# A change to a kernel

A Trainium2 kernel in raw Bass. Each change is traced through the code before it is run; then its result is given, and at the end why.

## The inputs

From the reference program:

~~~python
D_MODEL = 1024
BATCH = 1
SEQ = 512
DEPTH = 1
MEM_LEN = 256
HEAD_DIM = 64
CONV_CH = D_MODEL // 4
ATTN_HEADS = (3 * D_MODEL // 4) // HEAD_DIM
ATTN_WIDTH = ATTN_HEADS * HEAD_DIM
MIX_WIDTH = CONV_CH + ATTN_WIDTH
IN_WIDTH = 2 * CONV_CH + 3 * ATTN_WIDTH
CONV_KERNEL = 31
DILATED_BRANCHES = ((128, 1), (512, 4), (2048, 16))
ROPE_THETA = 10000.0
MEM_HEADS = 4
MEM_HEAD_DIM = D_MODEL // MEM_HEADS
N_GROUPS = 4
EXPERTS_PER_GROUP = 8
N_EXPERTS = N_GROUPS * EXPERTS_PER_GROUP
TOP_K = 2
EXPERT_FF = D_MODEL // 2
DISPATCH_BLOCK = 256
NORM_EPS = 1e-6
LN_EPS = 1e-5
N_HEADS_ATTN = 8
D_ATTN = N_HEADS_ATTN * HEAD_DIM
Q_BLOCK = 128
D_SSM = D_MODEL // 2
SSM_GROUP = 16
N_SSM_GROUPS = D_SSM // SSM_GROUP
SSM_STATE = 64
DT_MIN = 1e-3
DT_MAX = 1e-1
N_EXPERT_GROUPS = 4
N_EXPERTS_2 = N_EXPERT_GROUPS * EXPERTS_PER_GROUP
D_EXPERT = D_MODEL // 4
D_IN_PROJ = 3 * D_ATTN + N_HEADS_ATTN + D_SSM + 2 * D_MODEL
EPS = 1e-6
NEG_INF = -1e30
_drawn_inputs = setup_inputs
def setup_inputs(seed=0):
    out = dict(first_inputs(seed))
    for name, value in second_inputs(seed + 1).items():
        if name != "x":
            out[name + "_2"] = value
    return out
def setup_inputs(seed=0):
    import zlib
    import numpy as np
    out = dict(_drawn_inputs(seed))
    spreads = {}
    factors = {'xattn_norm_g': 4.065,
     'mem_norm_g': 3.891,
     'b_router': 5.224,
     'norm_mix_g_2': 3.472,
     'q_norm_g_2': 8.0,
     'k_norm_g_2': 6.496,
     'ssm_A_re_2': 64.0,
     'ssm_B_re_2': 3.155,
     'ssm_B_im_2': 3.254,
     'b_router_group_2': 28.421,
     'b_router_expert_2': 17.942,
     'b_group': 3.398,
     'norm_ffn_g_2': 5.241}
    for name, (base, spread) in spreads.items():
        noise = np.random.default_rng([zlib.crc32(name.encode()), seed]).standard_normal(out[name].shape)
        drawn = base * np.exp(spread * noise) if base else spread * noise
        out[name] = __import__('jax').numpy.asarray(drawn.astype(out[name].dtype))
    for name, factor in factors.items():
        out[name] = (out[name] * factor).astype(out[name].dtype)
    return out
~~~

## The kernel

This version passes the check below. Parts that the changes do not touch are left out, as marked.

~~~python
import math
from contextlib import ExitStack
import numpy as np
import concourse.bass as bass
from concourse import mybir
P = 128
F32 = mybir.dt.float32
I32 = mybir.dt.int32
ACT = mybir.ActivationFunctionType
ALU = mybir.AluOpType
AX = mybir.AxisListType.X
D = 1024
SEQ = 512
T = SEQ // P
KD = D // P
# ... lines 16 to 23 left out
NE = 32
# ... lines 25 to 27 left out
NOV = 16
NPAIR = NE // 2 + NOV // 2
FF1 = 512
FF2 = 256
H2 = 8
SS = 16
NU = 4
CH = 64
STEPS = SEQ // CH
PAIR = 512
# ... lines 38 to 43 stand in the diff
TWO_PI = 2 * math.pi
ROUND = 1.5 * 2.0 ** 23
COLS = {}
_n = 0
for _name, _w in [
    ("mix_g", KD), ("xattn_g", KD), ("mem_g", KD), ("moe_g", KD), ("conv_out_g", 2), ("attn_out_g", 6),
    ("dw_b", 2), ("dw_w", 2 * TAPS), ("mix2_g", KD), ("ffn2_g", KD), ("qn_g", 1), ("kn_g", 1),
    ("ssm_d", NU), ("a_re", SS), ("a_im", SS), ("log_dt", SS), ("forget_b", 1),
# ... lines 52 to 70 left out
def shared_semaphores():
    shared = {}
# ... lines 73 to 83 left out
        for what, n in names:
# ... lines 85 to 96 left out
        for what in ("scores", "masked", "probs", "turned", "pT", "rden", "pv", "out"):
# ... lines 98 to 108 left out
    for family, tags in (("sum", (("g1", 24), ("m4", 12), ("r3", 8), ("q5", 8), ("r5", 8), ("u", 4), ("glu", 4),
                                  ("fox", 12), ("mx", 32), ("r8", 8))),
                         ("out", (("g1", 24), ("m4", 12), ("fox", 12)))):
        base = 0
        for tag, n in tags:
            shared[f"{tag}_{family}"] = (f"dense_{family}", base)
            base += n
    for what, n in (("gexp", 2), ("gshift", 1), ("hmid", 16 * T), ("logits", T), ("onehot", T), ("ranks", T + 1),
                    ("slots", 3), ("table", 2), ("xinit", 16 * T), ("egate", 1), ("gtab", 1), ("gslot", 1)):
        shared[f"{what}9"] = (f"{what}6", n)
    shared["wr9_in"] = ("wr6_in", 16)
    for g in range(NG):
        shared[f"yadd9_{g}"] = (f"yadd6_{g}", 16 * EG)
    for what, family, first, n in (("lt", "sp_exp", 3, T), ("lsum", "k_done", 4, T), ("rowtok", "sp_ang", 1, 1),
# ... lines 123 to 135 stand in the diff
    return shared
SHARED = shared_semaphores()
def recycled_semaphores():
    names = [f"over6_{what}" for what in ("turned", "xready", "up_0", "up_1", "upsum", "silu", "hready", "hturned",
# ... lines 140 to 149 stand in the diff
RECYCLED = recycled_semaphores()
def build(nc, a, out):
    es = ExitStack()
    with es:
        def sb(name, shape, dt=F32):
            return es.enter_context(nc.sbuf_tensor(name, shape, dt))
        sems = {}
        def S(name):
            name = RECYCLED.get(name, name)
            name = SHARED.get(name, (name, 0))[0]
            if name not in sems:
                sems[name] = es.enter_context(nc.semaphore(name))
            return sems[name]
        def since(name):
            return SHARED.get(name, (name, 0))[1]
        ps = es.enter_context(nc.psum_tensor("ps", [P, 8, 512], F32))
        ring = sb("ring", [P, EXPERT_RING, KD * 512])
        spare = ring[:, RING:EXPERT_RING, :].rearrange("p a n -> p (a n)")
        kept = sb("kept", [P, 3 * T * D])
# ... lines 169 to 240 left out
        place = {}
# ... lines 242 to 248 left out
        def weight(nm):
            _, _, slot, kt, w, _ = place[nm]
            return ring[:, slot, 0:kt * w].rearrange("p (k n) -> p k n", k=kt)
        def arrived(pe, nm):
            part, _, slot, _, _, count = place[nm]
            pe.wait_ge(S(f"w_landed{int(part)}_{slot}"), since(f"w_landed{int(part)}_{slot}") + count)
        def place_of(nm):
            return ring[:, place[nm][2], :]
        def load_part(sp, part):
            for i, (nm, w, c0, c1) in enumerate(chunks):
                if (i >= n_first) != part:
                    continue
                _, j, slot, _, _, _ = place[nm]
                if j >= RING:
                    sp.wait_ge(S(f"w_used{int(part)}"), since(f"w_used{int(part)}") + j - RING + 1)
                if i == 1:
                    for dst, src in ((posi[:, :], a["positions"].unsqueeze(0).to_broadcast([P, SEQ])),
                                     (rows[:, :], a["rows"].to_broadcast([P, NROW])), (mask1[:, :], a["mask1"]),
                                     (tri[:, :], a["tri"]), (tokid[:, :], a["tokid"])):
                        sp.dma_start(dst, src).then_inc(S("par_in"), 16)
# ... lines 269 to 287 left out
        def norm_act(tag, src, width, tiles, dst, gain, at=0, eps=EPS):
# ... lines 289 to 293 left out
        def transposed_act(tag, dst, gain, n=KD):
# ... lines 295 to 297 left out
        def norm_dve(tag, src, width, tiles, mid, dst, gain, at=0, eps=EPS):
# ... lines 299 to 307 left out
        def transposed_dve(tag, dst, gain, n=KD):
# ... lines 309 to 311 left out
        def norm_pool(tag, tiles, at=0):
# ... lines 313 to 332 left out
        k1 = A1.take(6, SEQ)
# ... lines 334 to 362 left out
        def stage1_pe(pe):
# ... lines 364 to 372 left out
            for g in range(16 + 2):
                if g < 16:
# ... lines 375 to 381 left out
                    wv = weight(f"in{f // 4}")
# ... lines 383 to 387 left out
                        pe.sem_inc(S("w_used0"), 1)
# ... lines 389 to 408 left out
                pe.sem_inc(S("w_used0"), 1)
# ... lines 410 to 480 left out
            dve.sem_inc(S("halves_set"), 1)
# ... lines 482 to 577 left out
        def stage1_pool(pool):
# ... lines 579 to 584 left out
            for f in range(12):
# ... lines 586 to 589 left out
                dst = q1[:, f, :] if f < 6 else k1[:, f - 6, :]
# ... lines 591 to 788 left out
                pe.sem_inc(S("w_used0"), 1)
# ... lines 790 to 799 left out
                pe.sem_inc(S("w_used0"), 1)
# ... lines 801 to 852 left out
        def s5_scalars_dve(dve):
# ... lines 854 to 859 left out
            dve.sem_inc(S("sp_ra"), 1)
# ... lines 861 to 875 left out
            turn = junk[:, :].rearrange("p (s n) -> p s n", n=CH)
# ... lines 877 to 891 left out
            dve.sem_inc(S("tab_sin"), 1)
# ... lines 893 to 923 left out
            dve.sem_inc(S("sp_done"), 1)
# ... lines 925 to 1005 left out
                pool.sem_inc(S("g_ready"), 1)
# ... lines 1007 to 1041 left out
            dve.tensor_copy(KS[:, q, 32:256], ps[:, 7, 32:256]).then_inc(S("ks_ready"), 1)
# ... lines 1043 to 1056 left out
                pe.sem_inc(S("w_used0"), 1)
# ... lines 1058 to 1121 left out
                    dve.tensor_reduce(nmax[:, i:i + 1], ps[:, i % 2, 0:MEM], AX, ALU.min).then_inc(S("x5_max"), 1)
# ... lines 1123 to 1135 left out
        blk_e = sb("blk_e", [1, NOV + 2], I32)
# ... lines 1137 to 1140 left out
        hmid = nc.dram_tensor("hmid", [SEQ, D], F32).ap()
# ... lines 1142 to 1150 left out
        both = RT[:, 1024:1152].rearrange("p (t e) -> p t e", t=T)
# ... lines 1152 to 1157 left out
        def resnorm_pe(r, n, src, names, part, m=None):
            def turn(t):
                if t >= 2:
                    pe.wait_ge(S(f"{n}_hd"), since(f"{n}_hd") + t - 1)
                    pe.wait_ge(S(f"{n}_ha"), since(f"{n}_ha") + t - 1)
                if t == 3:
                    keep_busy(2, 2)
                pe.wait_ge(S(f"{n}_xn"), since(f"{n}_xn") + t + 1)
                pe.wait_ge(S(f"{n}_xa"), since(f"{n}_xa") + t + 1)
                turn_rows(t).then_inc(S(f"{n}_turned"), 1)
            def logits(t):
# ... lines 1169 to 1240 left out
        def resnorm_act(r, n, gain, m=None):
# ... lines 1242 to 1284 left out
        def resnorm_dve(r, n, gain, m=None):
# ... lines 1286 to 1400 left out
        def gates_pe(m):
            pe = nc.tensor
            pe.wait_ge(S(f"egate{m}"), since(f"egate{m}") + 1)
            for t in range(T):
                for c in range(2):
                    for h in range(2):
                        last = nc.tensor.matmul(ps[64 * h:64 * h + 64, 7, 0:NE], A64[:, t, c, :], egate[:, 2 * t + c, :],
                                                start=t == 0 and c == 0, stop=t == 3 and c == 1)
            last.then_inc(S(f"gtab{m}"), 1)
# ... lines 1410 to 1420 left out
        over = hl(RT, 1024, NE, SEQ // SLOT - 1)
# ... lines 1422 to 1427 left out
        def late_dve(m, piece):
# ... lines 1429 to 1519 left out
        xg = work[:, 0:4 * D].rearrange("p (a n) -> p a n", a=4)
        xTb = work[:, 4 * D:6 * D].rearrange("p (a k s) -> p a k s", a=2, k=KD)
        yb = work[:, 6 * D:8 * D].rearrange("p (a n) -> p a n", a=4)
        gb = work[:, 8 * D:8 * D + 512].rearrange("p (a n) -> p a n", a=2)
        hb = work[:, 8 * D + 512:9 * D].rearrange("p (a n) -> p a n", a=2)
        hTb = work[:, 9 * D:9 * D + 512].rearrange("p (a c s) -> p a c s", a=2, c=2)
        turned_x = ps[:, 2:4, :].rearrange("p a (b s) -> p (a b) s", s=P)
        def expert(o):
# ... lines 1528 to 1549 stand in the diff
            for k in range(KD):
# ... lines 1551 to 1562 stand in the diff
            for c in range(ff // 2 // P):
                last = nc.tensor.transpose(ps[:, bank, c * P:c * P + P], by_chunk(h, ff)[:, c, :], ident[:, :])
            return last
        def down_matmuls(bank, hT_, down, ff):
            nch = ff // 2 // P
            for i in range(2 * nch):
                for hf in range(2):
                    last = nc.tensor.matmul(ps[64 * hf:64 * hf + 64, bank, :],
                                            hT_[:, i % nch, 64 * (i // nch):64 * (i // nch) + 64],
# ... lines 1572 to 1579 stand in the diff
                if j:
                    n("xready", j)
                turn_tile(xg[:, j % 4, :]).then_inc(S(f"xturned{m}"), 1)
            pe.sem_inc(S(f"over{m}_upsum"), 2)
# ... lines 1584 to 1649 stand in the diff
            def take_x(j):
                n("xturned", j + 1)
                if j >= 2:
                    n("up", 2 * j - 2)
                dve.tensor_tensor(xTb[:, j % 2, :, :], turned_x,
                                  cols[:, g0:g0 + KD].unsqueeze(2).to_broadcast([P, KD, P]), ALU.mult
                                  ).then_inc(S(f"xready{m}"), 1)
# ... lines 1657 to 1682 stand in the diff
            def gather(j):
                if j >= 4:
                    pool.wait_ge(S(f"xturned{m}"), since(f"xturned{m}") + j - 3)
                pool.indirect_dma_start(out=xg[:, j % 4, :], out_offset=None, in_=hmid,
                                        in_offset=bass.IndirectOffsetOnAxis(ap=rowtok[:, j:j + 1], axis=0),
                                        bounds_check=SEQ - 1, oob_is_err=False).then_inc(S(f"xg{m}_{j % 4}"), 16)
# ... lines 1689 to 1691 left out
            for e in range(NE):
                pool.wait_ge(S(f"yready{m}"), since(f"yready{m}") + e + 1)
                if e >= NG:
                    pool.wait_ge(S(f"yadd{m}_{e % NG}"), since(f"yadd{m}_{e % NG}") + 16 * (e // NG))
                add_rows(pool, m, rowdst[:, expert(e):expert(e) + 1], yb[:, e % 4, :]).then_inc(S(f"yadd{m}_{e % NG}"), 16)
# ... lines 1697 to 1704 left out
        def added(pool, m):
            for g in range(NG):
                pool.wait_ge(S(f"yadd{m}_{g}"), since(f"yadd{m}_{g}") + 16 * EG)
        def add_rows(pool, m, rows_, src):
            return pool.indirect_dma_start(out=by_half(acc(m)), out_offset=bass.IndirectOffsetOnAxis(ap=rows_, axis=0),
                                           in_=src, in_offset=None, bounds_check=2 * SEQ - 1, oob_is_err=False,
                                           compute_op=ALU.add)
        def over_gather(pool, m, tokens):
# ... lines 1713 to 1764 stand in the diff
            n("xready", NE // 2)
            with pe.Fori(0, NOV // 2) as i:
                if m == 6:
                    keep_busy(2, 1)
                with pe.If(i < pairs):
                    pe.wait_ge(S(f"over{m}_x"), i * 16 + 16)
# ... lines 1771 to 1781 stand in the diff
                        pe.wait_ge(S(f"over{m}_hready"), b + 1)
                        turn_h(4 + p, hb[:, p, 0:ff // 2], ff).then_inc(S(f"over{m}_hturned"), 1)
                        n("yready", NE - 1 + p)
# ... lines 1785 to 1791 stand in the diff
            hw = ff // 2
            act.wait_ge(S(f"planned{m}"), since(f"planned{m}") + 1)
            pairs = act.value_load(n_blk[0:1, 0:1], min_val=0, max_val=NOV // 2)
            n = lambda what, v: act.wait_ge(S(f"{what}{m}"), since(f"{what}{m}") + v)
            act.sem_inc(S(f"over{m}_yready"), 2)
            with act.Fori(0, NOV // 2) as i:
                with act.If(i < pairs):
                    for p in range(2):
                        b = i * 2 + p
                        n("hready", NE - 1 + p)
                        act.wait_ge(S(f"over{m}_upsum"), b + 3)
                        nc.scalar.activation(gb[:, p, 0:hw], ps[:, p, 0:hw], ACT.Silu).then_inc(S(f"over{m}_silu"), 1)
                    act.wait_ge(S(f"over{m}_tokcol"), i * 3 + 3)
                    for p in range(2):
                        b = i * 2 + p
                        act.wait_ge(S(f"yadd{m}_{p}"), since(f"yadd{m}_{p}") + 16 * EG)
                        act.wait_ge(S(f"over{m}_ysum"), b + 3)
# ... lines 1809 to 1812 left out
        def over_dve(dve, m, ff, gain):
            hw = ff // 2
# ... lines 1815 to 1817 left out
            n = lambda what, v: dve.wait_ge(S(f"{what}{m}"), since(f"{what}{m}") + v)
            with dve.Fori(0, NOV // 2) as i:
                with dve.If(i < pairs):
                    n("up", NE - 2)
                    dve.wait_ge(S(f"over{m}_turned"), i + 1)
                    dve.wait_ge(S(f"over{m}_upsum"), i * 2 + 2)
# ... lines 1824 to 1826 left out
                    for p in range(2):
# ... lines 1828 to 1830 left out
                        dve.tensor_tensor(hb[:, p, 0:hw], gb[:, p, 0:hw], ps[:, p, hw:ff], ALU.mult).then_inc(
                            S(f"over{m}_hready"), 1)
                    for p in range(2):
                        b = i * 2 + p
                        n("ysum", NE - 1 + p)
                        dve.wait_ge(S(f"over{m}_ysum"), b + 1)
                        dve.wait_ge(S(f"over{m}_hturned"), b + 1)
                        dve.tensor_copy(hTb[:, p, 0:hw // P, :],
                                        ps[:, 4 + p, 0:hw].rearrange("p (c s) -> p c s", s=P)).then_inc(
                            S(f"over{m}_hTready"), 1)
            end_stage("dve", dve)
        def over_pool(pool, m):
            pairs = pool.value_load(n_blk[0:1, 0:1], min_val=0, max_val=NOV // 2)
            pool.sem_inc(S(f"over{m}_added"), 1)
            with pool.Fori(0, NOV // 2) as i:
                with pool.If(i < pairs):
# ... lines 1847 to 1850 left out
                    nc.gpsimd.tensor_copy(tokcol[:, 0:1], rowtok[:, bass.ds(i + (NE // 2 + 1), 1)]).then_inc(
                        S(f"over{m}_tokcol"), 1)
                    nc.gpsimd.tensor_copy(tokcol[:, 2:4], rowdst[:, bass.ds(i * 2 + NE, 2)]).then_inc(
                        S(f"over{m}_tokcol"), 1)
                    nc.gpsimd.tensor_copy(gcol[:, :], gslot[:, bass.ds(i * 2 + NE, 2)]).then_inc(
# ... lines 1856 to 1858 left out
                    pool.wait_ge(S(f"over{m}_turned"), i + 1)
# ... lines 1860 to 1872 left out
            pool.wait_ge(S(f"over{m}_store"), pairs * 32 + 16)
# ... lines 1874 to 1899 stand in the diff
            spare[:, at:at + int(np.prod(shape))])
        wk_ = lambda at, *shape: (lambda v: v if len(shape) == 1 else v.rearrange("p (a b) -> p a b", a=shape[0]))(
            work[:, at:at + int(np.prod(shape))])
        xn_flat = xn[:, :, :].rearrange("p t n -> p (t n)")
        xf_ = lambda at, *shape: (lambda v: v if len(shape) == 1 else v.rearrange("p (a b) -> p a b", a=shape[0]))(
            xn_flat[:, at:at + int(np.prod(shape))])
# ... lines 1906 to 1929 left out
        def entry_act(act):
# ... lines 1931 to 1935 left out
            def scale(t):
                act.wait_ge(S("n7_rstd"), since("n7_rstd") + t + 1)
                nc.scalar.activation(xn[:, t, 512:D], x[:, t, 512:D], ACT.Identity, scale=qn(t)).then_inc(S("n7_xa"), 1)
# ... lines 1939 to 1952 left out
        def entry_dve(dve):
# ... lines 1954 to 1958 left out
            def variances(t):
                w1, w2 = st[:, 8 + 2 * t:9 + 2 * t], st[:, 9 + 2 * t:10 + 2 * t]
# ... lines 1961 to 1964 left out
                dve.tensor_scalar(w2, st[:, 4 + t:5 + t], 1.0 / D, st[:, 16 + t:17 + t], ALU.mult, ALU.add).then_inc(
# ... lines 1966 to 1993 left out
        def s5_pe(pe):
# ... lines 1995 to 2005 left out
            pe.sem_inc(S("w_used1"), 1)
# ... lines 2007 to 2015 left out
            for hf in range(2):
# ... lines 2017 to 2026 left out
                pe.sem_inc(S("w_used1"), 1)
# ... lines 2028 to 2047 left out
                pe.sem_inc(S("w_used1"), 2)
# ... lines 2049 to 2075 left out
        def s5_turned_u(eng, b):
            dst = Ut[:, 4 * b:4 * b + 4, :, :].rearrange("p i q n -> p (i q n)")
# ... lines 2078 to 2081 left out
        def s5_dve(dve):
# ... lines 2083 to 2099 left out
            for hf in range(2):
# ... lines 2101 to 2124 left out
                dst = lambda c: Xs[:, c, 8 * hf:8 * hf + 8, 1:CH]
# ... lines 2126 to 2145 left out
        def gelu_tanh(act, hf):
# ... lines 2147 to 2163 left out
                dve.tensor_tensor(t_, t_, y, ALU.mult).then_inc(S("gelu_in"), 1)
                dve.wait_ge(S("gelu_tanh"), hf + 1)
                L(dve.scalar_tensor_tensor(t_, t_, 1.0, y, ALU.add, ALU.mult))
                dve.tensor_scalar(of_half(gl_a, hf), t_, 0.5, None, ALU.mult).then_inc(S("gelu"), 1)
# ... lines 2168 to 2170 left out
                dve.tensor_tensor(ysT[:, f, :], gl_a[:, f, :], gl_t[:, f, :], ALU.mult).then_inc(S("glu_done"), 1)
# ... lines 2172 to 2187 left out
        def fox_in_pe(pe):
            def tokens(c, nm, t):
                g = 4 * c + t
                bank = g if g < 8 else g - 4
# ... lines 2192 to 2197 left out
            def turn(part):
                pe.wait_ge(S("fox_qn"), 4 * (part + 1))
                for i in range(4 * part, 4 * part + 4):
                    if part:
                        eng = "dve" if i % 2 else "act"
                        pe.wait_ge(S(f"fox_placed_{eng}"), (i - 4) // 2 + 1)
                    for t in range(T):
                        last = nc.tensor.transpose(ps[:, i % 4, t * P:t * P + P],
                                                   qk[:, part * T + t, (i % 4) * P:(i % 4) * P + P], ident[:, :])
                    last.then_inc(S("fox_turned"), 1)
# ... lines 2208 to 2213 left out
                    pe.sem_inc(S("w_used1"), 1)
# ... lines 2215 to 2220 left out
                    pe.sem_inc(S("w_used1"), 1)
# ... lines 2222 to 2232 left out
                    pe.sem_inc(S("w_used1"), 1)
# ... lines 2234 to 2263 left out
        def fox_place(eng, i):
            dst = q2[:, i, :] if i < 4 else k2[:, i - 4, :]
# ... lines 2266 to 2270 left out
        def fox_in_dve(dve):
            def L(i):
                link("dve", dve, i)
            def normed(part):
                dve.wait_ge(S("fox_rstd"), part + 1)
                dve.wait_ge(S("fox_out"), since("fox_out") + 4 * (part + 1))
                for g in range(4 * part, 4 * part + 4):
                    v = qk[:, g, :].rearrange("p (h d) -> p h d", d=64)
                    dve.tensor_tensor(v, v, qstat[:, 128 + g * 8:136 + g * 8].unsqueeze(2).to_broadcast([P, 8, 64]),
                                      ALU.mult).then_inc(S("fox_qn"), 1)
# ... lines 2281 to 2332 left out
                        pe.sem_inc(S("w_used1"), 1)
# ... lines 2334 to 2371 left out
        def fox_pool(pool):
            def build(hp, m):
                nc.gpsimd.tensor_tensor(bias2(hp, m).rearrange("p (t n) -> p t n", t=T),
                                        Fb[:, 2 * hp + m, :].rearrange("p (t n) -> p t n", t=T),
                                        causal.unsqueeze(1).to_broadcast([P, T, P]), ALU.add).then_inc(S("f2_bias"), 1)
            pool.wait_ge(S("F_in"), 16)
            pool.wait_ge(S("causal_in"), 16)
            pool.wait_ge(S("glu_done"), NU)
# ... lines 2380 to 2382 left out
            for hp in range(H2 // 2):
                for k in range(8):
                    i, t, m = 8 * hp + k, k // 2, k % 2
                    pool.wait_ge(S("f2_masked"), since("f2_masked") + i + 1)
                    if t < T - 1:
                        nc.gpsimd.tensor_copy(bias2(hp, m)[:, t * P:t * P + P], Fb[:, 2 * hp + m, t * P:t * P + P]
                                              ).then_inc(S("f2_bias"), 1)
# ... lines 2390 to 2392 left out
                    if k and by_pool(j):
                        n = (j % 8 // 2 + 1) * P
                        pool.wait_ge(S("f2_rden"), since("f2_rden") + j + 1)
                        nc.gpsimd.tensor_scalar(prf(j)[:, 0:n], prf(j)[:, 0:n], rden[:, j:j + 1], None, ALU.mult
                                                ).then_inc(S("f2_norm_pool"), 1)
        def fox_dve(dve):
            for i in range(N2 + 8):
                if i < N2:
# ... lines 2401 to 2403 left out
                    dve.wait_ge(S("f2_bias"), bias_count(i))
# ... lines 2405 to 2452 left out
        def mix2_pe(pe):
            for c in range(2):
                for b, (nm, src, kt) in enumerate((("ga", hT, KD), ("gs", hT, KD), ("pa", oT, 4), ("ps", ysT, 4))):
                    if c == 0 and b == 1:
                        pe.wait_ge(S("f2_out"), since("f2_out") + H2 // 2)
                    if c == 0 and b == 2:
                        pe.wait_ge(S("glu_done"), NU)
# ... lines 2460 to 2462 left out
                    for i in range(4):
# ... lines 2464 to 2469 left out
                        if i == 0 and (c or b):
                            pe.wait_ge(S("mx_sum"), since("mx_sum") + 16 * c + 4 * b)
                            pe.sem_inc(S("w_used1"), 1)
            pe.wait_ge(S("mx_sum"), since("mx_sum") + 32)
            pe.sem_inc(S("w_used1"), 1)
# ... lines 2475 to 2502 left out
        @block.sync
        def _(sp):
# ... lines 2505 to 2514 stand in the diff
            for b in range(2):
                sp.wait_ge(S(f"g_out{b}"), 16 * SS // 2)
# ... lines 2517 to 2524 stand in the diff
            stage1_pe(pe)
            pe.wait_ge(S("par_in"), 16 * 5)
            attn1_pe(pe)
            mem_pe(pe)
            resnorm_pe("r3", "n5", lambda k: hT[:, k, :], ["w_out0", "w_out1"], 0)
# ... lines 2530 to 2537 stand in the diff
            entry_pe(pe)
            s5_pe(pe)
            glu_pe(pe)
            fox_in_pe(pe)
            fox_pe(pe)
# ... lines 2543 to 2550 stand in the diff
            act.dma_start(memx, a["mem"][0].rearrange("(t p) n -> p t n", p=P)).then_inc(S("mem_in"), 16)
            attn1_act(act)
            mem_act(act)
# ... lines 2554 to 2560 stand in the diff
            glu_act(act)
            fox_in_act(act)
# ... lines 2563 to 2569 stand in the diff
            stage1_dve(dve)
            attn1_dve(dve)
            mem_dve(dve)
            resnorm_dve("r3", "n5", "xattn_g")
# ... lines 2574 to 2580 stand in the diff
            glu_dve(dve)
            fox_in_dve(dve)
            fox_dve(dve)
# ... lines 2584 to 2590 stand in the diff
            stage1_pool(pool)
# ... lines 2592 to 2687 left out
~~~

## The check

Each version is built for the chip and then run in the instruction-level simulator with its race detector on. The run must end, and the outputs must be finite and agree with the reference within bounds. A version can fail by a data race, a semaphore race, a deadlock, NaN or inf, wrong values, a read of memory that it has not written, or a refusal by the build. The simulator fills memory that was never written with NaN and refuses most reads of bytes that still belong to an earlier tile. The race detector takes semaphore waits and drains, with what follows from them, as order. Queue order serves between TensorE's matmuls and transposes, except in the row-tile case below; on another engine it does not order a compute instruction's write after an earlier compute instruction's read, whatever the distance. It also counts as data races, when nothing orders them, two engines on one PSUM bank and 32-partition quadrant, reads included; two matmuls from different row tiles of one tiling mode into one bank and quadrant; and two Pool instructions in which different Q7 cores both read or both write the same 16 partitions, the cores being counted from each operand's start partition. A wait on an engine's compute instruction covers its earlier compute instructions. Most reads of SBUF or PSUM bytes last written under another tensor's name are refused, padding included.

## Change 1, to the kernel above

~~~diff
--- before.py
+++ after.py
@@ -38,6 +38,8 @@
 RING = 4
 EXPERT_RING = 6
 WORK = 12288
+PLACES1 = 9
+PLACES2 = 18
 EPS = 1e-6
 LN_EPS = 1e-5
 BIG = 1e30
@@ -123,13 +125,13 @@
                                    ("planned", "sp_tab", 1, 1)):
         shared[f"{what}6"] = (family, first)
         shared[f"{what}9"] = (family, first + n)
-    for what, n in (("up", NE), ("silu", NE), ("hready", NE), ("hturned", NE), ("hTready", NE), ("ysum", NE),
+    for what, n in (("upa", NE), ("up", NE), ("silu", NE), ("hready", NE), ("hturned", NE), ("hTready", NE), ("ysum", NE),
                     ("yready", NE), ("xturned", NE // 2), ("xready", NE // 2)):
         shared[f"{what}9"] = (f"{what}6", n)
     for q in range(4):
         shared[f"xg9_{q}"] = (f"xg6_{q}", 16 * NE // 2 // 4)
-    for i in range(6):
-        shared[f"w9_{i}"] = (f"w6_{i}", (16 if i % 2 else 32) * len(range(i // 2, NE, 3)))
+    for i in range(PLACES1):
+        shared[f"w9_{i}"] = (f"w6_{i}", 16 * len(range(i, 3 * NE, PLACES1)))
     for slot in range(RING):
         shared[f"w_landed1_{slot}"] = (f"w_landed0_{slot}", 16 * 16 // RING)
     shared["w_used1"] = ("w_used0", 16)
@@ -140,10 +142,12 @@
                                           "hTready", "down_0", "down_1", "ysum", "yready", "tokcol", "added")]
     taken = {name.replace("over6", "over9"): name for name in names}
     later = ("u_out", "f_out", "u_turned", "ut_act", "ut_dve", "v_sum", "s5_rot", "x_ready", "y_sum", "yst_out", "yt_sum",
-             "x_zero", "ysT_out", "glu_done", "fox_qn", "fox_placed_act", "fox_placed_dve", "f2_norm", "f2_bias", "f2_norm_pool", "w9_6", "w9_7", "w9_8", "w9_9", "w9_10", "w9_11")
+             "x_zero", "ysT_out", "glu_done", "fox_qn", "fox_placed_act", "fox_placed_dve", "f2_norm", "f2_bias", "f2_norm_pool",
+             "gelu", "gelu_in", "gelu_tanh") + tuple(f"w9_{i}" for i in range(PLACES1, PLACES2))
     earlier = ("raw_ready", "rot_c_ready", "swapped", "swap_used", "rotated", "conv_tap", "conv_turned", "conv_done",
                "ctok_in", "ln_done", "ln_sig", "angles", "ln_var", "ln_rstd", "sines", "perm_in", "zeros", "zeroed",
-               "halves_set", "a1_norm_act", "id_in", "mem_in", "sp_ra", "sp_sin", "x5_max", "x5_norm")
+               "halves_set", "a1_norm_act", "id_in", "mem_in", "sp_ra", "sp_sin", "x5_max", "x5_norm",
+               "g_ready", "gt_turned", "gt_out", "hq_in", "ks_ready", "bc_in")
     assert len(later) == len(earlier)
     taken.update(zip(later, earlier))
     return taken
@@ -1528,22 +1532,34 @@
             return o % NG * EG + o // NG
         def step(eng):
             eng.sem_inc(S("steps"), 1)
-        def expert_views(ff, places, e):
-            place = e % places
-            if places == 3 and place < 2:
-                up, down = (ring[:, 4:6, :], ring[:, 3, :]) if place else (ring[:, 0:2, :], ring[:, 2, :])
-            else:
-                size = 3 * KD * ff
-                in_ring = places * 2 // 3
-                if place < in_ring:
-                    at = (place + 2) % in_ring * size
-                    wv = ring[:, :, :].rearrange("p a n -> p (a n)")[:, at:at + size]
-                    up, down = wv[:, 0:2 * KD * ff], wv[:, 2 * KD * ff:size]
-                else:
-                    at = (places - 1 - place) * size
-                    up, down = kept[:, at + size - 2 * KD * ff:at + size], kept[:, at:at + size - 2 * KD * ff]
-                up = up.rearrange("p (w n) -> p w n", w=2)
-            return up, down.rearrange("p (c n) -> p c n", n=D)
+        def unit_order():
+            order = []
+            for e in range(NE + 1):
+                order += [("a", e)] * (e < NE) + [("d", e - 1)] * (e > 0) + [("b", e)] * (e < NE)
+            return order
+        UNITS = unit_order()
+        UNIT_AT = {unit: at for at, unit in enumerate(UNITS)}
+        OVER_UNITS = {unit: 3 * NE + at for at, unit in enumerate((("a", 0), ("b", 0), ("a", 1), ("b", 1), ("d", 0), ("d", 1)))}
+        PLACE_ORDER = ([("ring", i) for i in (0, 1, 4, 5, 2, 3)] + [("kept", i) for i in (1, 2, 0)],
+                       [("ring", 2 * i + h) for i in (3, 4, 5, 0, 1, 2) for h in range(2)]
+                       + [("kept", 2 * i + h) for i in (1, 2, 0) for h in range(2)])
+        def n_places(ff):
+            return PLACES1 if ff == FF1 else PLACES2
+        def unit_view(ff, at):
+            where, i = PLACE_ORDER[ff != FF1][at % n_places(ff)]
+            size = KD * ff
+            base = ring[:, :, :].rearrange("p a n -> p (a n)") if where == "ring" else kept
+            return base[:, size * i:size * i + size]
+        def unit_landed(pe, m, ff, unit):
+            at = UNIT_AT[unit]
+            name = f"w{m}_{at % n_places(ff)}"
+            pe.wait_ge(S(name), since(name) + 16 * (at // n_places(ff) + 1))
+        def unit_eaten(sp, m, at):
+            kind, e = UNITS[at]
+            name = {"a": f"upa{m}", "b": f"up{m}", "d": f"ysum{m}"}[kind]
+            sp.wait_ge(S(name), since(name) + e + 1)
+        def by_rows(view):
+            return view.rearrange("p (c n) -> p c n", n=D)
         def by_chunk(v, ff):
             return v.rearrange("p (i c) -> p c i", c=ff // 2 // P)
         def turn_tile(src):
@@ -1551,12 +1567,12 @@
                 last = nc.tensor.transpose(ps[:, 2 + k // 4, (k % 4) * P:(k % 4) * P + P], src[:, k * P:k * P + P],
                                            ident[:, :])
             return last
-        def up_matmuls(bank, xT, up, ff):
+        def up_matmuls(dst, xT, view, ff, k0=0, k1=KD):
             hw = ff // 2
-            for k in range(KD):
+            for k in range(k0, k1):
                 for hf in range(2):
-                    last = nc.tensor.matmul(ps[64 * hf:64 * hf + 64, bank, 0:ff].rearrange("p (w n) -> p w n", w=2),
-                                            xT[:, k, :], up[:, :, k * ff + hf * hw:k * ff + hf * hw + hw],
+                    last = nc.tensor.matmul(dst[64 * hf:64 * hf + 64, :], xT[:, k, :],
+                                            view[:, k * ff + hf * hw:k * ff + hf * hw + hw],
                                             start=k == 0, stop=k == KD - 1)
             return last
         def turn_h(bank, h, ff):
@@ -1572,8 +1588,8 @@
                                             down[:, i, hf * 512:hf * 512 + 512],
                                             start=i == 0, stop=i == 2 * nch - 1)
             return last
-        def moe_pe(pe, m, ff, places):
-            lag = 1 if ff == FF1 else 2
+        def moe_pe(pe, m, ff):
+            gate, linear = ps[:, 0, 0:ff // 2], ps[:, 1, 0:ff // 2]
             n = lambda what, v: pe.wait_ge(S(f"{what}{m}"), since(f"{what}{m}") + v)
             def turn(j):
                 pe.wait_ge(S(f"xg{m}_{j % 4}"), since(f"xg{m}_{j % 4}") + 16 * (j // 4 + 1))
@@ -1584,66 +1600,63 @@
             pe.sem_inc(S(f"over{m}_ysum"), 2)
             keep_busy(0, 5)
             turn(0)
-            for i in range(NE + lag):
+            for i in range(NE + 1):
+                j = i - 1
                 if i == 8:
                     late_pe(m)
                 if i < NE:
-                    g = 2 * (i % places)
-                    pe.wait_ge(S(f"w{m}_{g}"), since(f"w{m}_{g}") + 32 * (i // places + 1))
+                    xT = xTb[:, i // 2 % 2, :, 64 * (i % 2):64 * (i % 2) + 64]
+                    unit_landed(pe, m, ff, ("a", i))
                     n("xready", i // 2 + 1)
-                    if i >= 2:
-                        n("hready", i - 1)
-                    up_matmuls(i % 2, xTb[:, i // 2 % 2, :, 64 * (i % 2):64 * (i % 2) + 64],
-                               expert_views(ff, places, i)[0], ff).then_inc(S(f"up{m}"), 1)
-                    if i == 0:
-                        gates_pe(m)
-                    if i % 2 == 0 and i // 2 + 1 < NE // 2:
-                        turn(i // 2 + 1)
-                j = i - 1
-                if 0 <= j < NE:
+                    if i:
+                        n("silu", i)
+                    up_matmuls(gate, xT, unit_view(ff, UNIT_AT["a", i]), ff, 0, KD // 2)
+                if j >= 0:
                     n("hready", j + 1)
                     if j >= 2:
                         n("hTready", j - 1)
                     turn_h(4 + j % 2, hb[:, j % 2, 0:ff // 2], ff).then_inc(S(f"hturned{m}"), 1)
-                j = i - lag
+                if i < NE:
+                    up_matmuls(gate, xT, unit_view(ff, UNIT_AT["a", i]), ff, KD // 2, KD).then_inc(S(f"upa{m}"), 1)
+                if i == 0:
+                    gates_pe(m)
                 if j >= 0:
-                    g = 2 * (j % places) + 1
-                    pe.wait_ge(S(f"w{m}_{g}"), since(f"w{m}_{g}") + 16 * (j // places + 1))
+                    unit_landed(pe, m, ff, ("d", j))
                     n("hTready", j + 1)
                     if j >= 2:
                         n("yready", j - 1)
                     if j == 1:
                         n("gslot", 1)
-                    down_matmuls(6 + j % 2, hTb[:, j % 2, :, :], expert_views(ff, places, j)[1], ff).then_inc(
+                    down_matmuls(6 + j % 2, hTb[:, j % 2, :, :], by_rows(unit_view(ff, UNIT_AT["d", j])), ff).then_inc(
                         S(f"ysum{m}"), 1)
-        def moe_act(act, m, ff, places, w_down):
-            lag = 1 if ff == FF1 else 2
+                if i < NE:
+                    unit_landed(pe, m, ff, ("b", i))
+                    if i:
+                        n("hready", i)
+                    up_matmuls(linear, xT, unit_view(ff, UNIT_AT["b", i]), ff).then_inc(S(f"up{m}"), 1)
+                    if i % 2 == 0 and i // 2 + 1 < NE // 2:
+                        turn(i // 2 + 1)
+        def moe_act(act, m, ff):
             hw = ff // 2
             n = lambda what, v: act.wait_ge(S(f"{what}{m}"), since(f"{what}{m}") + v)
-            for i in range(NE + lag):
+            for i in range(NE + 1):
                 if i < NE:
-                    n("up", i + 1)
+                    n("upa", i + 1)
                     if i >= 2:
                         n("hready", i - 1)
-                    nc.scalar.activation(gb[:, i % 2, 0:hw], ps[:, i % 2, 0:hw], ACT.Silu).then_inc(S(f"silu{m}"), 1)
+                    nc.scalar.activation(gb[:, i % 2, 0:hw], ps[:, 0, 0:hw], ACT.Silu).then_inc(S(f"silu{m}"), 1)
                 if i == 0:
                     n("gtab", 1)
                     nc.scalar.copy(gslot[:, 0:NE], ps[:, 7, 0:NE]).then_inc(S(f"gslot{m}"), 1)
                     n("gslot", 1)
-                j = i - lag
+                j = i - 1
                 if j >= 0:
                     n("ysum", j + 1)
                     if j >= 4:
                         act.wait_ge(S(f"yadd{m}_{j % 4}"), since(f"yadd{m}_{j % 4}") + 16 * (j // 4))
                     nc.scalar.activation(yb[:, j % 4, :], ps[:, 6 + j % 2, :], ACT.Identity,
                                          scale=gslot[:, expert(j):expert(j) + 1]).then_inc(S(f"yready{m}"), 1)
-                    n("yready", j + 1)
-                    e = j + places
-                    if e < NE:
-                        down = expert_views(ff, places, e)[1].rearrange("p (h c) n -> p h (c n)", h=2)
-                        act.dma_start(down, w_down[0, expert(e)].rearrange("(h i c) n -> i h (c n)", h=2, c=hw // P)).then_inc(
-                            S(f"w{m}_{2 * (e % places) + 1}"), 16)
-        def moe_dve(dve, m, ff, gain, places):
+        def moe_dve(dve, m, ff, gain):
             hw = ff // 2
             n = lambda what, v: dve.wait_ge(S(f"{what}{m}"), since(f"{what}{m}") + v)
             g0 = COLS[gain][0]
@@ -1657,26 +1670,27 @@
             late_dve(m, 0)
             take_x(0)
             for i in range(NE + 1):
-                if i in (2, 3, 4):
-                    late_dve(m, i - 1)
-                if i < NE:
-                    n("silu", i + 1)
-                    if i >= 2:
-                        n("hturned", i - 1)
-                    dve.tensor_tensor(hb[:, i % 2, 0:hw], gb[:, i % 2, 0:hw], ps[:, i % 2, hw:ff], ALU.mult).then_inc(
-                        S(f"hready{m}"), 1)
-                    if i % 2 == 0 and i // 2 + 1 < NE // 2:
-                        take_x(i // 2 + 1)
                 j = i - 1
                 if j >= 0:
                     n("hturned", j + 1)
-                    if j == 9:
-                        late_dve(m, 4)
                     if j >= 2:
                         n("ysum", j - 1)
                     dve.tensor_copy(hTb[:, j % 2, 0:hw // P, :],
                                     ps[:, 4 + j % 2, 0:hw].rearrange("p (c s) -> p c s", s=P)).then_inc(
                         S(f"hTready{m}"), 1)
+                if i < NE:
+                    n("silu", i + 1)
+                    n("up", i + 1)
+                    if i >= 2:
+                        n("hturned", i - 1)
+                    dve.tensor_tensor(hb[:, i % 2, 0:hw], gb[:, i % 2, 0:hw], ps[:, 1, 0:hw], ALU.mult).then_inc(
+                        S(f"hready{m}"), 1)
+                    if i % 2 == 0 and i // 2 + 1 < NE // 2:
+                        take_x(i // 2 + 1)
+                if i in (2, 3, 4):
+                    late_dve(m, i - 1)
+                if i == 9:
+                    late_dve(m, 4)
         def moe_pool(pool, m):
             pool.wait_ge(S(f"rowtok{m}"), since(f"rowtok{m}") + 1)
             pool.wait_ge(S(f"hmid{m}"), since(f"hmid{m}") + 16 * T)
@@ -1713,52 +1727,50 @@
             pool.indirect_dma_start(out=xg[:, 0, :], out_offset=None, in_=hmid,
                                     in_offset=bass.IndirectOffsetOnAxis(ap=tokens, axis=0),
                                     bounds_check=SEQ - 1, oob_is_err=False).then_inc(S(f"over{m}_x"), 16)
-        def moe_sp(sp, m, wa, wb, wc, ff, places):
-            nch = ff // 2 // P
-            def load_up(e):
-                up = expert_views(ff, places, e)[0]
-                for w, dst in ((wa, up[:, 0, :]), (wb, up[:, 1, :])):
-                    sp.dma_start(dst, w[0, expert(e)].rearrange("(p k) n -> p (k n)", p=P)).then_inc(
-                        S(f"w{m}_{2 * (e % places)}"), 16)
-            def load_down(e):
-                down = expert_views(ff, places, e)[1].rearrange("p (h c) n -> p h (c n)", h=2)
-                sp.dma_start(down, wc[0, expert(e)].rearrange("(h i c) n -> i h (c n)", h=2, c=nch)).then_inc(
-                    S(f"w{m}_{2 * (e % places) + 1}"), 16)
-            if places == 3:
-                sp.wait_ge(S("w_used0"), since("w_used0") + 14)
-                load_up(0)
-                sp.wait_ge(S("x5_pv"), since("x5_pv") + KD)
-                for b in range(2):
-                    sp.wait_ge(S(f"g_out{b}"), 16 * SS // 2)
-                load_up(1)
-                sp.wait_ge(S("w_used0"), since("w_used0") + 15)
-                load_down(0)
-                sp.wait_ge(S("w_used0"), since("w_used0") + 16)
-                load_down(1)
-            else:
-                sp.wait_ge(S("w_used1"), since("w_used1") + 19)
-                for e in range(2):
-                    load_up(e)
-                    load_down(e)
-                load_up(2)
-                sp.wait_ge(S("w_used1"), since("w_used1") + 21)
-                load_down(2)
-                load_up(3)
-                load_down(3)
-            sp.wait_ge(S(f"logits{m}"), since(f"logits{m}") + T)
-            sp.wait_ge(S(f"n{m}_turned"), since(f"n{m}_turned") + T)
-            sp.wait_ge(S(f"hmid{m}"), since(f"hmid{m}") + 16 * T)
-            for e in range(places * 2 // 3, places):
-                load_up(e)
-                if places == 3:
+        def unit_source(ff, kind, wa, wb, wc, e):
+            if kind == "d":
+                return wc[0, e].rearrange("(h i c) n -> i h (c n)", h=2, c=ff // 2 // P)
+            return (wa if kind == "a" else wb)[0, e].rearrange("(p k) n -> p (k n)", p=P)
+        def unit_target(ff, kind, at):
+            view = unit_view(ff, at)
+            return view.rearrange("p (h n) -> p h n", h=2) if kind == "d" else view
+        def moe_sp(sp, m, wa, wb, wc, ff):
+            def free1(at):
+                if at == 0:
+                    sp.wait_ge(S("w_used0"), since("w_used0") + 14)
+                if at == 2:
+                    sp.wait_ge(S("x5_pv"), since("x5_pv") + KD)
+                    for b in range(2):
+                        sp.wait_ge(S(f"g_out{b}"), 16 * SS // 2)
+                if at in (4, 5):
+                    sp.wait_ge(S("w_used0"), since("w_used0") + 11 + at)
+                if at == 6:
+                    normed()
+                if at == 8:
                     sp.wait_ge(S(f"xinit{m}"), since(f"xinit{m}") + 16 * T)
-                load_down(e)
-                if e == 4:
+            def free2(at):
+                if at == 0:
+                    sp.wait_ge(S("w_used1"), since("w_used1") + 19)
+                if at in (8, 10):
+                    sp.wait_ge(S("w_used1"), since("w_used1") + 16 + at // 2)
+                if at == 12:
+                    normed()
+                if at == 16:
                     sp.wait_ge(S(f"xinit{m}"), since(f"xinit{m}") + 16 * T)
-            for e in range(places, NE):
-                sp.wait_ge(S(f"up{m}"), since(f"up{m}") + e - places + 1)
-                load_up(e)
-        def over_pe(pe, m, ff, places):
+            def normed():
+                sp.wait_ge(S(f"logits{m}"), since(f"logits{m}") + T)
+                sp.wait_ge(S(f"n{m}_turned"), since(f"n{m}_turned") + T)
+                sp.wait_ge(S(f"hmid{m}"), since(f"hmid{m}") + 16 * T)
+            for at, (kind, e) in enumerate(UNITS):
+                if at >= n_places(ff):
+                    unit_eaten(sp, m, at - n_places(ff))
+                elif ff == FF1:
+                    free1(at)
+                else:
+                    free2(at)
+                sp.dma_start(unit_target(ff, kind, at), unit_source(ff, kind, wa, wb, wc, expert(e))).then_inc(
+                    S(f"w{m}_{at % n_places(ff)}"), 16)
+        def over_pe(pe, m, ff):
             pe.wait_ge(S(f"planned{m}"), since(f"planned{m}") + 1)
             pairs = pe.value_load(n_blk[0:1, 0:1], min_val=0, max_val=NOV // 2)
             n = lambda what, v: pe.wait_ge(S(f"{what}{m}"), since(f"{what}{m}") + v)
@@ -1771,11 +1783,13 @@
                     turn_tile(xg[:, 0, :]).then_inc(S(f"over{m}_turned"), 1)
                     for p in range(2):
                         b = i * 2 + p
-                        n("hready", NE - 1 + p)
+                        n("hready", NE)
                         pe.wait_ge(S(f"over{m}_xready"), i + 1)
                         pe.wait_ge(S(f"over{m}_up_{p}"), i * 32 + 32)
-                        up_matmuls(p, xTb[:, 0, :, 64 * p:64 * p + 64], expert_views(ff, places, NE - places + p)[0],
-                                   ff).then_inc(S(f"over{m}_upsum"), 1)
+                        for w, kind in enumerate("ab"):
+                            last = up_matmuls(ps[:, p, ff // 2 * w:ff // 2 * w + ff // 2], xTb[:, 0, :, 64 * p:64 * p + 64],
+                                              unit_view(ff, OVER_UNITS[kind, p]), ff)
+                        last.then_inc(S(f"over{m}_upsum"), 1)
                     for p in range(2):
                         b = i * 2 + p
                         n("hTready", NE - 1 + p)
@@ -1785,7 +1799,7 @@
                         pe.wait_ge(S(f"over{m}_hTready"), b + 1)
                         pe.wait_ge(S(f"over{m}_down_{p}"), i * 16 + 16)
                         pe.wait_ge(S(f"over{m}_yready"), b + 1)
-                        down_matmuls(6 + p, hTb[:, p, :, :], expert_views(ff, places, NE - places + p)[1],
+                        down_matmuls(6 + p, hTb[:, p, :, :], by_rows(unit_view(ff, OVER_UNITS["d", p])),
                                      ff).then_inc(S(f"over{m}_ysum"), 1)
             end_stage("pe", pe)
         def over_act(act, m, ff):
@@ -1874,26 +1888,26 @@
             step(pool)
             after_stage(pool, (STAGES_TO_MOE1 if m == 6 else STAGES_TO_MOE2) + 1)
             pool.sem_inc(S("pool_over"), 1)
-        def over_sp(sp, m, wa, wb, wc, ff, places):
-            nch = ff // 2 // P
+        def over_sp(sp, m, wa, wb, wc, ff):
             sp.wait_ge(S(f"planned{m}"), since(f"planned{m}") + 1)
             pairs = sp.value_load(n_blk[0:1, 0:1], min_val=0, max_val=NOV // 2)
-            n = lambda what, v: sp.wait_ge(S(f"{what}{m}"), since(f"{what}{m}") + v)
             with sp.Fori(0, NOV // 2) as i:
                 with sp.If(i < pairs):
+                    es = [sp.value_load(blk_e[0:1, bass.ds(i * 2 + p, 1)], min_val=0, max_val=NE - 1) for p in range(2)]
                     for p in range(2):
-                        b = i * 2 + p
-                        up, down = expert_views(ff, places, NE - places + p)
-                        e = sp.value_load(blk_e[0:1, bass.ds(b, 1)], min_val=0, max_val=NE - 1)
-                        n("up", NE - places + p + 1)
-                        sp.wait_ge(S(f"over{m}_upsum"), b + 1)
-                        for w, dst in ((wa, up[:, 0, :]), (wb, up[:, 1, :])):
-                            sp.dma_start(dst, w[0, bass.ds(e, 1)].rearrange("o (p k) n -> p (o k n)", p=P)).then_inc(
+                        sp.wait_ge(S(f"over{m}_upsum"), i * 2 + p + 1)
+                        for kind, w in (("a", wa), ("b", wb)):
+                            at = OVER_UNITS[kind, p]
+                            unit_eaten(sp, m, at - n_places(ff))
+                            sp.dma_start(unit_target(ff, kind, at),
+                                         w[0, bass.ds(es[p], 1)].rearrange("o (p k) n -> p (o k n)", p=P)).then_inc(
                                 S(f"over{m}_up_{p}"), 16)
-                        n("ysum", NE - places + p + 1)
-                        sp.wait_ge(S(f"over{m}_ysum"), b + 1)
-                        sp.dma_start(down.rearrange("p (h c) n -> p h (c n)", h=2),
-                                     wc[0, bass.ds(e, 1)].rearrange("o (h i c) n -> i (o h) (c n)", h=2, c=nch)
+                    for p in range(2):
+                        at = OVER_UNITS["d", p]
+                        unit_eaten(sp, m, at - n_places(ff))
+                        sp.wait_ge(S(f"over{m}_ysum"), i * 2 + p + 1)
+                        sp.dma_start(unit_target(ff, "d", at),
+                                     wc[0, bass.ds(es[p], 1)].rearrange("o (h i c) n -> i (o h) (c n)", h=2, c=ff // 2 // P)
                                      ).then_inc(S(f"over{m}_down_{p}"), 16)
         STAGES_TO_MOE1 = 1 + 1 + 1 + 2
         sp_ = lambda at, *shape: (lambda v: v if len(shape) == 1 else v.rearrange("p (a b) -> p a b", a=shape[0]))(
@@ -2505,10 +2519,10 @@
             for t in range(T):
                 sp.dma_start(x[:, t, :], a["x"][0, t * P:t * P + P, :]).then_inc(S(f"x_tile_{t}"), 16)
             load_part(sp, False)
-            moe_sp(sp, 6, a["w1"], a["w3"], a["w2"], FF1, 3)
+            moe_sp(sp, 6, a["w1"], a["w3"], a["w2"], FF1)
             sp.wait_ge(S("planned6"), since("planned6") + 1)
             sp.dma_start(final_g, a["final_norm_g"].unsqueeze(0).to_broadcast([P, D])).then_inc(S("fg_in"), 16)
-            over_sp(sp, 6, a["w1"], a["w3"], a["w2"], FF1, 3)
+            over_sp(sp, 6, a["w1"], a["w3"], a["w2"], FF1)
             sp.wait_ge(S("pool_over"), 1)
             for t in range(T):
                 sp.dma_start(xn[:, t, :], hres[t * P:t * P + P, :]).then_inc(S(f"xback_{t}"), 16)
@@ -2517,8 +2531,8 @@
                 sp.wait_ge(S(f"h_out{b}"), 16 * SS // 4)
             sp.wait_ge(S("t_out"), 16 * STEPS)
             load_part(sp, True)
-            moe_sp(sp, 9, a["w_expert_gate_2"], a["w_expert_up_2"], a["w_expert_down_2"], FF2, 6)
-            over_sp(sp, 9, a["w_expert_gate_2"], a["w_expert_up_2"], a["w_expert_down_2"], FF2, 6)
+            moe_sp(sp, 9, a["w_expert_gate_2"], a["w_expert_up_2"], a["w_expert_down_2"], FF2)
+            over_sp(sp, 9, a["w_expert_gate_2"], a["w_expert_up_2"], a["w_expert_down_2"], FF2)
         @block.tensor
         def _(pe):
             pe.wait_ge(S("id_in"), 32)
@@ -2530,8 +2544,8 @@
             xattn_pe(pe)
             resnorm_pe("r5", "n6", lambda k: hT[:, k, :], ["w_xo0", "w_xo1"], 0, 6)
             ranks_pe(6)
-            moe_pe(pe, 6, FF1, 3)
-            over_pe(pe, 6, FF1, 3)
+            moe_pe(pe, 6, FF1)
+            over_pe(pe, 6, FF1)
             pe.wait_ge(S("pool_over"), 1)
             for name in sorted(RECYCLED.values()):
                 pe.sem_clear(S(name))
@@ -2543,8 +2557,8 @@
             mix2_pe(pe)
             resnorm_pe("r8", "n9", lambda k: mixT[:, k, :], ["w_out_20", "w_out_21"], 1, 9)
             ranks_pe(9)
-            moe_pe(pe, 9, FF2, 6)
-            over_pe(pe, 9, FF2, 6)
+            moe_pe(pe, 9, FF2)
+            over_pe(pe, 9, FF2)
         @block.scalar
         def _(act):
             stage1_act(act)
@@ -2554,7 +2568,7 @@
             resnorm_act("r3", "n5", "xattn_g")
             xattn_act(act)
             resnorm_act("r5", "n6", "moe_g", 6)
-            moe_act(act, 6, FF1, 3, a["w2"])
+            moe_act(act, 6, FF1)
             over_act(act, 6, FF1)
             entry_act(act)
             s5_act(act)
@@ -2563,7 +2577,7 @@
             fox_act(act)
             mix2_act(act)
             resnorm_act("r8", "n9", "ffn2_g", 9)
-            moe_act(act, 9, FF2, 6, a["w_expert_down_2"])
+            moe_act(act, 9, FF2)
             over_act(act, 9, FF2)
         @block.vector
         def _(dve):
@@ -2574,7 +2588,7 @@
             xattn_dve(dve)
             resnorm_dve("r5", "n6", "moe_g", 6)
             slots_dve(6)
-            moe_dve(dve, 6, FF1, "moe_g", 3)
+            moe_dve(dve, 6, FF1, "moe_g")
             over_dve(dve, 6, FF1, "moe_g")
             entry_dve(dve)
             s5_dve(dve)
@@ -2584,7 +2598,7 @@
             mix2_dve(dve)
             resnorm_dve("r8", "n9", "ffn2_g", 9)
             slots_dve(9)
-            moe_dve(dve, 9, FF2, "ffn2_g", 6)
+            moe_dve(dve, 9, FF2, "ffn2_g")
             over_dve(dve, 9, FF2, "ffn2_g")
         @block.gpsimd
         def _(pool):
~~~

### Trace

1. Diff inventory.
- Constants: PLACES1 = 9, PLACES2 = 18. SHARED gains `upa` and re-bases `w9_0..8`. RECYCLED gains the gelu names and its w9 names become `w9_9..17`, with six more donors.
- `expert_views` becomes a unit order (a, d, b) and `unit_view` over `ring` and `kept`.
- `up_matmuls` takes a destination and a k range.
- `moe_pe`: gate in bank 0, linear in bank 1, turned h in banks 4/5, down in 6/7.
- `moe_act`: silu after `upa`, no DMA issue.
- `moe_dve`: the hT copy now precedes the product; the `late_dve` calls move.
- `moe_sp`: one 16-count DMA per unit, with `free1`/`free2`.
- `over_*`: OVER_UNITS places.

2. Recycled lengths. Later adds gelu, gelu_in, gelu_tanh (3), and its w9 names go from 6 to 9 (3 more): +6. Earlier adds g_ready, gt_turned, gt_out, hq_in, ks_ready, bc_in: +6. The assert holds. Last uses of the six donors before the clear are mostly in left-out lines.

3. Landing counts. UNITS has 96 entries: a0=0, b0=1, then a_e=3e-1, d_(e-1)=3e, b_e=3e+1, and d31=95. Place i gets len(range(i, 96, 9)) loads of 16, which is the `w9_i` base. PE waits 16*(at//places+1). The next load on a place follows `unit_eaten`, and PE consumed that unit only after waiting for its landing. Closed.

4. FF1 places: 4096 columns, one ring slot each. at 0,1 are slots 0,1 (w_used0 14); at 2,3 are slots 4,5 (x5_pv, g_out); at 4 is slot 2 (11+4=15); at 5 is slot 3 (16). The removed code used the same pairs. at 6,7 are kept 4096..12287 after `normed()`; at 8 is kept 0..4095 after xinit. The same as before.

5. FF2 places: 2048 columns. at 0..5 are ring halves 6..11, and at 6,7 are halves 0,1, all at 19. at 8,9 are slot 1 at 20; at 10,11 are slot 2 at 21. The old code waited 21 for both slots. The last two chunks must then be in slots 1 and 2, consecutive, so chunk 19 is slot 1, released by count 20. Part 0 shows the same one-by-one release at 15 and 16. Kept half 2 (4096..6143) is now loaded before xinit9, where the old code waited. In stage 6 the same columns are loaded before xinit6, which suggests that xinit reads only 0..4095; the view itself is left out.

6. PE first trips. i=0: a0 in full, upa=1, `gates_pe`, b0, up=1, turn(1). Could `egate` now deadlock? DVE i=0 now needs up 1, which follows `gates_pe`. In the old code DVE could not pass `take_x(1)` before `gates_pe` either, so egate came before that point; `late_dve(m, 0)` also precedes it. No cycle.
i=1: first half of a1 after silu 1; turn_h(0) after hready 1; upa=2; d0 after hTready 1, which DVE issues at the head of its i=1 after hturned 1; then b1 after hready 1. ACT silu(1) needs upa 2 only.
i=30: turn(16) is skipped. i=32: turn_h(31), d31. Nothing waits in a circle.

7. Bank 0: PE overwrites after `n("silu", i)`. Bank 1: after `n("hready", i)`. ACT reads only 0 and DVE only 1, so they do not share a bank. The interleaved turn_h goes to 4/5, so the gate group's start flag in bank 0 is not disturbed. `hb` is guarded by hturned, `gb` by hready i-1, `hTb` by ysum.

8. Over stage. at 96..101 map to distinct places; for FF1 `unit_eaten` takes units 87..92. PE waits `n("hready", NE)` before rewriting banks 0/1, which implies the last silu too. The gate group is finished before the linear group starts in the same bank, so the second start clears only bits of a finished group. In `over_sp` the local `es` is function-local and does not touch the ExitStack.

9. Moved `late_dve` calls. Pieces 1..3 now follow the product of i=2,3,4; PE reaches `late_pe` only at i=8. Piece 4 moves from j == 9 (DVE i=10, after `n("hturned", 10)` and before hTready 10) to the end of i == 9, after hready 10. Is its position tied to a bank? `late_pe(m)` at PE i=8 makes a TensorE result, which lands in PSUM. Its body is left out. ACT has no late piece and Pool cannot read PSUM, as the Trainium skill's PSUM page states, so a DVE piece would read it.

10. Which bank could survive until old j == 9? Banks 0/1 are wholly rewritten by up(8), up(9) at FF1; 2/3 by turn(5); 6/7 by down(7), down(8). Only banks 4/5, columns 256..511, remain, since turn_h writes 0:ff//2.
In bank 4 the old order would conflict at FF2, where lag = 2: turn_h(10) needed hready 11, which was issued before piece 4. In bank 5 the old order was clean: turn_h(9) had finished (hturned 10) and turn_h(11) waits hTready 10, after piece 4. That points to bank 5.

11. The new order for bank 5. DVE i=9 issues hready 10 and then piece 4. PE i=10 does `n("hready", 10)`, `n("hTready", 8)`, then `turn_h(4 + 9 % 2, ...)`, which writes bank 5. Neither wait covers piece 4, which comes later on DVE. The removed `n("hturned", 10)` before piece 4 was what ordered it. Disjoint columns do not help: the PSUM page says that any two engines on one bank and quadrant collide. A bank 4 result would be safe here, but the old order contradicts it.

12. The turned-x path: turn(j) after xready j, take_x(j) after xturned j+1 and up 2j-2; `up` now closes b, which follows a. Closed.

13. Weighing. Place and semaphore arithmetic hold in the printed lines. Less certain are the donors and kept half 2. The sharpest danger is piece 4 against turn_h(9) in bank 5, met first in stage 6 around expert 9; it rests on deduction about a body not printed. The forecast is a data race, with a pass not far behind.

Verdict before the run: it fails with a data race (chance of passing: 46 in 100).

### Result

The version failed with a data race.

~~~text
PsumBankConflict: PSUM bank conflict (core 0): PE WRITE(ps) and the earlier DVE READ(ps) both use PSUM bank 5, partitions 0-31, and nothing orders them: the earlier instruction is DVE instruction #669 and engine PE is only synchronized with DVE instructions through #668.
Prior Instruction I-10200 : DVE TensorScalarPtr wait:S[table6]>=2 out=[dt.int32@rowtok_set+16:[[25, 64], [1, 8]]] in=[dt.float32@ps_set+3008:[[4096, 64], [2, 8]], 512] op0=AluOpType.add reverse0=False op1=AluOpType.bypass reverse1=False apply_transpose=False is_tensor_scalar_addr=False is_scalar_tensor_tensor=False is_tensor_tensor_scan=False negate_second_output=False  update:S[dve_chain]++1
Current Instruction I-2873 :  PE Matmult wait:S[hTready6]>=8 out=[dt.float32@ps_set+2560:[[4096, 128], [1, 128]]] in=[dt.float32@ident_set:[[128, 128], [1, 128]], dt.float32@work_set+8960:[[12288, 128], [2, 128]]] start_tensor_calc=True stop_tensor_calc=True is_transpose=True tile_size=(128, 128) tile_position=(0, 0) 
~~~

## Trying a fix

Step 11 of the trace found this. DVE #669, reading `ps` column 3008 (bank 5, column 448), is in piece 4; the PE write to bank 5 after `hTready6` 8 is `turn_h(9)`, covered only through #668. A repair must put piece 4 between `hturned` 10 and `hTready` 10.

~~~diff
--- before.py
+++ after.py
@@ -1674,4 +1674,6 @@
                 if j >= 0:
                     n("hturned", j + 1)
+                    if j == 9:
+                        late_dve(m, 4)
                     if j >= 2:
                         n("ysum", j - 1)
@@ -1690,6 +1692,4 @@
                 if i in (2, 3, 4):
                     late_dve(m, i - 1)
-                if i == 9:
-                    late_dve(m, 4)
         def moe_pool(pool, m):
             pool.wait_ge(S(f"rowtok{m}"), since(f"rowtok{m}") + 1)
~~~

The wait for `hturned` 10 puts `turn_h(9)` before piece 4, and `turn_h(11)`, the next write to bank 5, waits for `hTready` 10, issued after it. PE needs nothing from piece 4 to reach `hturned` 10, so no cycle arises. Pieces 1 to 3 ran earlier in this stage without a report. The risk left is what the early stop hid: the over stage, the recycled donors, the release of slot 1 at count 20 and the kept half loaded before `xinit9`. Chance of passing: 72 in 100.

The patched version stopped with an error in the simulator.

~~~text
RuntimeError: Attempt to update semaphore #148 hq_in but it's being used by a software dma
~~~

### A second try, on top of the first

The bank 5 race is gone; it hid a second fault. The message says that `hq_in` belongs to a software DMA, yet something else updates it. Change 1 made it a donor: paired from the list ends, `w9_15` takes `hq_in` and `w9_17` takes `bc_in`. `pe.sem_clear` and the sync queue's `sp.dma_start` then update a semaphore that a Pool DMA likely raised in left-out lines. `bc_in` may be the same. The repair needs counters free of Pool DMAs, without raising the total. `par_in` ends at 5 * 16 = 80. `w_used0` ends at 16 + 21 = 37, since four free slots at `w_used1` 21 leave no chunk open, and the sync queue has waited for that before unit 17. Riding on these needs no clear.

~~~diff
--- before.py
+++ after.py
@@ -136,4 +136,6 @@
         shared[f"w_landed1_{slot}"] = (f"w_landed0_{slot}", 16 * 16 // RING)
     shared["w_used1"] = ("w_used0", 16)
+    shared["w9_15"] = ("par_in", 16 * 5)
+    shared["w9_17"] = ("w_used0", 16 + 21)
     return shared
 SHARED = shared_semaphores()
@@ -144,9 +146,9 @@
     later = ("u_out", "f_out", "u_turned", "ut_act", "ut_dve", "v_sum", "s5_rot", "x_ready", "y_sum", "yst_out", "yt_sum",
              "x_zero", "ysT_out", "glu_done", "fox_qn", "fox_placed_act", "fox_placed_dve", "f2_norm", "f2_bias", "f2_norm_pool",
-             "gelu", "gelu_in", "gelu_tanh") + tuple(f"w9_{i}" for i in range(PLACES1, PLACES2))
+             "gelu", "gelu_in", "gelu_tanh") + tuple(f"w9_{i}" for i in range(PLACES1, PLACES2) if i not in (15, 17))
     earlier = ("raw_ready", "rot_c_ready", "swapped", "swap_used", "rotated", "conv_tap", "conv_turned", "conv_done",
                "ctok_in", "ln_done", "ln_sig", "angles", "ln_var", "ln_rstd", "sines", "perm_in", "zeros", "zeroed",
                "halves_set", "a1_norm_act", "id_in", "mem_in", "sp_ra", "sp_sin", "x5_max", "x5_norm",
-               "g_ready", "gt_turned", "gt_out", "hq_in", "ks_ready", "bc_in")
+               "g_ready", "gt_turned", "gt_out", "ks_ready")
     assert len(later) == len(earlier)
     taken.update(zip(later, earlier))
~~~

`hq_in` and `bc_in` are no longer cleared or reused, and both lists shrink by two, so the assert and the semaphore total hold. Units 15 and 17 count from 80 and 37; their loads follow every earlier wait on those semaphores. The risks are a left-out increment of `par_in` or `w_used1` beyond the counts read here, a further donor whose last use is unsuitable, and the stage 9 loads and over stage, which may not have run yet. Chance of passing: 66 in 100.

The patched version passed the check.

The run confirms that the bank 5 race is gone and that `hq_in` was unfit; the patched version was not run on a chip. The patch cures both faults. Exchanging `bc_in` was a guess at left-out lines: no run shows that a Pool DMA raises it, or that the exchange was needed. "A repair must put piece 4 between `hturned` 10 and `hTready` 10" is false: between `hturned` 9 and `hready` 10 the printed waits order it too. Piece 4's new place is given up: it again precedes the copy for `hTready` 10.

## Why change 1 failed

The check and the first message decide the race, and the Trainium skill's PSUM page says the same of the chip: a TensorE write and a VectorE read in one bank and quadrant at once raise `PSUM_COLLISION`, even on disjoint columns. Before the change, piece 4 stood behind `n("hturned", 10)` and ahead of the copy that makes `hTready` 10. turn_h(9) was therefore over, and turn_h(11) waited for that copy. A chip could be harmed when the two overlap (not run).

The second fault has its rule from the second message: the simulator can refuse an update that something other than a Pool DMA makes to a semaphore that a software DMA is using. Before the change `hq_in` was no donor, so it was neither cleared nor raised by the sync queue's loads. The message does not say which of the two it refused.

The trace in hindsight. Steps 10 and 11 decided the race. They inferred bank 5 from the old order of piece 4, then found turn_h(9) covered only by `hready` 10 and `hTready` 8. That piece 4 reads PSUM, and in bank 5, was deduced from a left-out body, and the message bears it out. Step 5's chunk slots, and xinit reading only columns 0..4095, were deduced too; the patched version keeps the loads that rest on both, and the check reported nothing against them.

Step 2 counted the donors but left their uses open, and step 13 named them as less certain. The second run showed that this mattered: `hq_in` was unfit.

To carry over. When a block that reads or writes PSUM is moved ahead of a wait on its engine or behind an increment, as piece 4 was moved ahead of `n("hturned", 10)`, list which TensorE writes to that bank the wait kept clear of it, and which writes the increments already issued before the block release. Check the bank and quadrant, not only the columns. When a semaphore is recycled, check what kind of instruction raised it first, not only that the lists have equal length.
